# A change to a kernel

A Trainium2 kernel in Tile. Each change is traced through the code before it is run; then its result is given, and at the end why.

## The inputs

From the reference program:

~~~python
D_MODEL = 1024
BATCH = 1
SEQ = 512
DEPTH = 2
GRID_W = 64
CTX_LEN = 256
ATTN_BLOCK = 128
ROPE_BASE = 10000.0
RMS_EPS = 1e-6
DIFF_HEADS = 4
DIFF_HEAD_DIM = 64
NA_HEADS = 8
NA_HEAD_DIM = 64
NA_WIN_ROWS_MAX = 8
NA_WIN_COLS = 16
MLA_HEADS = 8
MLA_Q_RANK = 256
MLA_KV_RANK = 128
MLA_NOPE_DIM = 64
MLA_ROPE_DIM = 32
MLA_V_DIM = 64
RET_HEADS = 4
RET_QK_DIM = 64
RET_V_DIM = 128
RET_CHUNK = 128
N_EXPERTS = 16
EC_CAPACITY_FACTOR = 2
EXPERT_FF = 1024
DIFF_WIDTH = DIFF_HEADS * 2 * DIFF_HEAD_DIM
NA_WIDTH = NA_HEADS * NA_HEAD_DIM
EVEN_IN = 3 * DIFF_WIDTH + 3 * NA_WIDTH
EVEN_OUT = DIFF_WIDTH + NA_WIDTH
MLA_QK_DIM = MLA_NOPE_DIM + MLA_ROPE_DIM
MLA_WIDTH = MLA_HEADS * MLA_V_DIM
RET_QK_WIDTH = RET_HEADS * RET_QK_DIM
RET_V_WIDTH = RET_HEADS * RET_V_DIM
ODD_IN = MLA_Q_RANK + MLA_KV_RANK + MLA_ROPE_DIM + 2 * RET_QK_WIDTH + 2 * RET_V_WIDTH
ODD_OUT = MLA_WIDTH + RET_V_WIDTH
N_EVEN = (DEPTH + 1) // 2
N_ODD = DEPTH // 2
~~~

The reference program's inputs, by name, type and shape:

~~~text
x: float32 [1, 512, 1024]
c: float32 [1, 1024]
ctx: float32 [1, 256, 1024]
c_ctx: float32 [1024]
ada_w: float32 [2, 1024, 6144]
ada_b: float32 [2, 6144]
norm_mix: float32 [2, 1024]
norm_ffn: float32 [2, 1024]
final_norm: float32 [1024]
even_w_in: float32 [1, 1024, 3072]
even_w_out: float32 [1, 1024, 1024]
diff_lambda: float32 [1, 4, 64]
diff_subln: float32 [1, 128]
na_rpb: float32 [1, 8, 15, 31]
odd_w_in: float32 [1, 1024, 1952]
odd_w_out: float32 [1, 1024, 1024]
mla_q_norm: float32 [1, 256]
mla_w_uq: float32 [1, 256, 768]
mla_kv_norm: float32 [1, 128]
mla_w_ukv: float32 [1, 128, 1024]
ret_decay_logit: float32 [1, 2, 4]
moe_router: float32 [2, 1024, 16]
moe_w1: float32 [2, 16, 1024, 1024]
moe_w3: float32 [2, 16, 1024, 1024]
moe_w2: float32 [2, 16, 1024, 1024]
~~~

## The kernel

This version passes the check below. Parts that the changes do not touch are left out, as marked.

~~~python
import math
from collections import deque
from contextlib import ExitStack
from itertools import islice
import numpy as np
import concourse.bass as bass
import concourse.tile as tile
from concourse import mybir
F32 = mybir.dt.float32
F32R = mybir.dt.float32r
U32 = mybir.dt.uint32
I32 = mybir.dt.int32
AF = mybir.ActivationFunctionType
OP = mybir.AluOpType
AX = mybir.AxisListType
# ... lines 16 to 20 left out
NE = 16
EPS = 1e-6
# ... lines 23 to 28 left out
NA_LAG = 2
# ... lines 30 to 33 left out
def _host_constants():
    f = np.float32
    c = {}
    c["ident"] = np.eye(128, dtype=f)
# ... lines 38 to 51 left out
    for kind, (c0, b) in enumerate(((0, 0), (16, 8), (48, 32))):
        cq = c0 + np.arange(128) // 8
        ck = b + np.arange(256) // 8
        st = np.clip(cq - 8, 0, 48)
        ok = (ck[None] >= st[:, None]) & (ck[None] < st[:, None] + 16)
        m[:, kind] = np.where(ok, 0.0, -1e30)
    c["namask"] = m
# ... lines 59 to 78 left out
def _host_arrays(inp):
# ... lines 80 to 110 left out
    a["moe_w1"] = g["moe_w1"]
    a["moe_w3"] = g["moe_w3"]
    a["moe_w2"] = g["moe_w2"]
    a.update(_host_constants())
# ... lines 115 to 121 stand in the diff
    with ExitStack() as root:
        perm = root.enter_context(tc.tile_pool(name="perm", bufs=1))
        dram = root.enter_context(tc.tile_pool(name="dram", bufs=1, space=DRAM))
        tri = root.enter_context(tc.tile_pool(name="tri", bufs=3, side="right", reuse_waits="tile"))
# ... lines 126 to 129 left out
        ident = perm.tile([P, P], F32, name="ident", tag="ident")
# ... lines 131 to 134 left out
        V.memset(eps, EPS)
# ... lines 136 to 139 left out
        V.tensor_scalar(subln, subln, SUB, None, op0=OP.mult)
# ... lines 141 to 144 left out
        rtile = {}
        def perm_rows(dr, i):
            ap = dr
            return bass.AP(ap.tensor, ap.offset + 16 * i * D, [[D, 16], [64 * D, 8], [1, D]])
# ... lines 149 to 165 stand in the diff
            br = wps[0].tile([P, 512], F32, name="adab", tag="br", bufs=1)
            bsrc = a["ada_b"][0:1, 0:2048]
            for h in range(2):
                S.dma_start(br[64 * h:64 * h + 64, :], bass.AP(bsrc.tensor, bsrc.offset + 512 * h, [[1024, 2], [0, 32], [1, 512]]))
            ps = pp.tile([P, 512], F32, name="ps_ada", tag="pv", bufs=1)
            ws = []
            for n in range(8):
                h, j = n // 4, n % 4
                w = wps[n % 4 // 2].tile([P, 2, 2, 512], F32, name="w_ada", tag="w")
                for kk in range(2):
                    src = a["ada_w"][0, (2 * j + kk) * P:(2 * j + kk + 1) * P, :]
                    ada_ins[7] = Y.dma_start(w[:, kk], bass.AP(src.tensor, src.offset + 512 * h, [[6 * D, P], [1024, 2], [1, 512]]))
                between(n)
                ws.append(w)
                if n >= 4 - 1 and j == 3:
                    hp = slice(64 * h, 64 * h + 64)
                    for k in range(8):
                        for m in range(2):
                            r = 64 * h + 32 * m
                            T.matmul(ps[r:r + 32, :], csil[:, k, :], ws[4 * h + k // 2][:, k % 2, m, :], start=(k == 0), stop=(k == 7))
                    row = sm.tile([P, 512], F32, name="mrow", tag="t2k", bufs=T2K)
                    V.tensor_tensor(row[hp], ps[hp], br[hp], op=OP.add)
                    pt = pp.tile([P, 4, P], F32, name="ps_adat", tag="tr", bufs=1)
                    for c4 in range(4):
                        T.transpose(pt[:, c4, 0:64], row[hp, c4 * P:(c4 + 1) * P], ident[hp, hp])
# ... lines 191 to 193 left out
                    for v in range(2):
                        ada_ins[8] = V.scalar_tensor_tensor(Asc[0][0][:, v, ks], modT[0][:, 1, v, ks], 1.0, norm_t[:, 0, ks], op0=OP.add, op1=OP.mult)
                    yield
        def ada(l, g, csil, wp, pp, sm):
            def load(k):
                w = wp.tile([P, 2048], F32, name="w_ada", tag="w")
                Y.dma_start(w, a["ada_w"][l, k * P:(k + 1) * P, g * 2048:(g + 1) * 2048])
                return w
            br = wp.tile([P, 512], F32, name="adab", tag="br", bufs=1)
            bsrc = a["ada_b"][l:l + 1, g * 2048:(g + 1) * 2048]
            S.dma_start(br, bass.AP(bsrc.tensor, bsrc.offset, [[512, 4], [0, 32], [1, 512]]))
            depth = 2
            ws = deque(load(k) for k in range(depth))
            yield
            ps = pp.tile([P, 512], F32, name="ps_ada", tag="mm")
            for k in range(8):
                w = ws.popleft()
                for j in range(4):
# ... lines 212 to 218 stand in the diff
            yield
            pt = pp.tile([P, 4, P], F32, name="ps_adat", tag="mm")
            for c4 in range(4):
                T.transpose(pt[:, c4, :], row[:, c4 * P:(c4 + 1) * P], ident)
            for c4 in range(4):
                src = pt[:, c4, :].rearrange("p (jh jl q) -> p jh jl q", jh=2, jl=2)[:, :, :, 0:2]
                dst = modT[l][:, 2 * g:2 * g + 2, :, c4::4].rearrange("p m v jl -> p m jl v")
                V.tensor_copy(dst, src)
            for s in range(2):
                if 1 + 3 * s in (2 * g, 2 * g + 1):
                    for v in range(2):
                        V.scalar_tensor_tensor(Asc[l][s][:, v, :], modT[l][:, 1 + 3 * s, v, :], 1.0, norm_t[:, 2 * s + l, :], op0=OP.add, op1=OP.mult)
            if g:
                for half in range(2):
                    j = 2 * (g - 1) + half
                    G.dma_start(garow[l][g - 1, :, half * 512:(half + 1) * 512], row[32 * j:32 * j + 2, :])
        def rstd_pow(dst, ssq, n):
            G.tensor_scalar(dst, ssq, 1.0 / n, EPS, op0=OP.mult, op1=OP.add)
            G.tensor_tensor(dst, dst, mhalf[:, :dst.shape[1]], op=OP.pow)
        def rstd_cols(dst, ssq, n):
            S.activation(dst, ssq, AF.Sqrt, bias=eps[:dst.shape[0]], scale=1.0 / n)
            V.reciprocal(dst, dst)
        def softmax_route(aff, nt, sm):
            mx = sm.tile([P, 4], F32, name="r_mx", tag="r_mx")[:, :nt]
            V.tensor_reduce(mx, aff, op=OP.max, axis=AX.X)
            V.tensor_tensor(aff, aff, mx.unsqueeze(2).to_broadcast([P, nt, 16]), op=OP.subtract)
            S.activation(aff, aff, AF.Exp)
            V.tensor_reduce(mx, aff, op=OP.add, axis=AX.X)
            V.reciprocal(mx, mx)
            V.tensor_tensor(aff, aff, mx.unsqueeze(2).to_broadcast([P, nt, 16]), op=OP.mult)
        def topk(affT, n, cap, vals, idx, sm):
            work = [sm.tile([16, 256], F32, name="tk_w", tag="tk_w")[:, :n] for _ in range(2)]
            iu = sm.tile([16, 64], U32, name="tk_i", tag="tk_i")[:, :cap]
            cur, late = affT, None
            for r in range(cap // 8):
                s = slice(8 * r, 8 * r + 8)
                V.max(vals[:, s], cur)
                if late is not None:
                    V.max_index(*late)
                late = iu[:, s], vals[:, s], cur
# ... lines 259 to 261 left out
            V.max_index(*late)
            V.tensor_copy(idx, iu)
        def load_unit(wp, wu, w_ap, c0, n, c1=None):
            m = n + (0 if c1 is None else 32)
            if n > P:
                u = [wu.tile([P, 8, m], F32R, name="wh", tag="wu") for _ in range(2)]
            else:
                t = wu.tile([P, 2, 8, n], F32R, name="wu", tag="wu")
                u = [t[:, 0], t[:, 1]]
            for c in range(0, m, P):
# ... lines 272 to 274 left out
                Y.dma_start(w, w_ap[:, src:src + b].rearrange("(k p) n -> p k n", p=P))
                split(u[0][:, :, c:c + b], u[1][:, :, c:c + b], w)
            return u
        def split(hi, lo, src):
            S.copy(hi, src)
# ... lines 280 to 292 left out
        def load_wout(name, pool, tag, ws, n):
            for q in range(len(ws), len(ws) + n):
                w = pool.tile([P, 2, D], F32, name="w_out", tag=tag)
                Y.dma_start(w, a[name][q * 256:(q + 1) * 256, :].rearrange("(k p) n -> p k n", p=P))
                ws.append(w)
        def split_wout(ws, order, slots, r):
# ... lines 299 to 302 left out
            for n, q in enumerate(order):
                wh = new("woh")
                for k in range(2):
                    S.copy(wh[:, k, :], ws[q][:, k, :])
                    yield
# ... lines 308 to 312 left out
        def pre0():
# ... lines 314 to 316 left out
            wu = st.enter_context(tc.tile_pool(name="p0u", bufs=4, reuse_waits="tile"))
# ... lines 318 to 331 left out
            with tc.tile_pool(name="p0q", bufs=2, space=PSUM, reuse_waits="tile") as pp, \
                    tc.tile_pool(name="p0o", bufs=1, side="right", reuse_waits="tile") as xo, \
                    tc.tile_pool(name="p0t", bufs=2, side="right", reuse_waits="tile") as sm:
# ... lines 335 to 341 left out
                out_phase(0, lambda i, j: cats[i // 2][:, j, :, i % 2 * P:i % 2 * P + P], parts, sp, xres, rows, xo, sm, pp, lambda: wl.ahead(NW[0][0] + 7, Y))
            return st, wl
        def mix0(st, st_h, wu, stage):
            hx = st_h.enter_context(tc.tile_pool(name="p0h", bufs=1, side="right", reuse_waits="tile"))
            pp = st.enter_context(tc.tile_pool(name="p0p", bufs=2, space=PSUM, reuse_waits="tile"))
            wp = st.enter_context(tc.tile_pool(name="p0w", bufs=2, reuse_waits="tile"))
            lo = st.enter_context(tc.tile_pool(name="p0a", bufs=1, reuse_waits="tile"))
            bp = st.enter_context(tc.tile_pool(name="p0b", bufs=1, reuse_waits="tile"))
            sm = st.enter_context(tc.tile_pool(name="p0s", bufs=2, reuse_waits="tile"))
            st_a = ExitStack()
            aw = st_a.enter_context(tc.tile_pool(name="p0aw", bufs=2, reuse_waits="tile"))
            csil = lo.tile([P, 8, 32], F32, name="csil", tag="csil")
            S.dma_start(csil, a["cp"])
            S.dma_start(ident, a["ident"])
            S.dma_start(norm_t, a["norm_t"])
            S.activation(csil, csil, AF.Silu)
# ... lines 358 to 360 left out
            xb = [wu.tile([P, 2, D], F32, name=f"xb{n}", tag="wu") for n in range(2)]
# ... lines 362 to 365 left out
            for h in range(4):
                if h == 1:
                    jobs += [("v", 1024, 256, "vv", 0), ("v", 1280, 256, "vv", 1)]
                jobs += [("q", 128 * h, P, "d", h), ("k", 512 + 128 * h, P, "d", h)]
            jobs += [("q", 1536, P, "n", 0), ("k", 2048, P, "n", 0), ("v", 2560, 256, "nv", 0), ("v", 2816, 256, "nv", 1)]
            for h in range(1, 4):
                jobs += [("q", 1536 + 128 * h, P, "n", h), ("k", 2048 + 128 * h, P, "n", h)]
            units, qk, cur = {}, {}, [0]
            rope_of = {}
            nvt = {}
            def prep(n):
                if n < len(jobs) and n not in units:
                    units[n] = load_unit(wp, wu, a["even_w_in"], jobs[n][1], jobs[n][2])
            def between(n):
                if n < 3:
                    for i in (2 * n, 2 * n + 1):
                        Y.dma_start(xt[i], perm_rows(a["x"], i) if i < 4 else a["ctx"][(i - 4) * P:(i - 3) * P, :])
                if n == UNIT0:
                    prep(0)
            with tc.tile_pool(name="p0ax", bufs=2, reuse_waits="tile") as ax:
                first = ada_first(csil, [aw, ax], pp, sm, between)
                for g in range(2):
# ... lines 388 to 394 left out
                    for k in range(4 * g, 4 * g + 4):
                        pt = pp.tile([P, 8, P], F32, name="ps_h", tag="S")
                        for i in range(6):
                            T.transpose(pt[:, i, :], xt[i][:, k * P:(k + 1) * P], ident)
                        for v, (n0, n1) in enumerate(((0, 512), (512, 768))):
                            h = sm.tile([P, 512], F32, name="h32", tag="t2k", bufs=T2K)[:, :n1 - n0]
                            A1, B1 = Asc[0][0][:, v, k:k + 1], modT[0][:, 0, v, k:k + 1]
                            act = S.activation(h, pt[:, n0 // P:n1 // P, :].rearrange("p a b -> p (a b)"), AF.Identity, bias=B1, scale=A1)
                            if k == 4 and v == 0:
                                behind = act
                            V.tensor_copy(hh[:, k, n0:n1], h)
                            (V if k % 2 else G).tensor_tensor(hl[:, k, n0:n1], h, hh[:, k, n0:n1].bitcast(F32), op=OP.subtract)
            after = [tc.issue_after(x.ins) for x in (ada_ins[7], ada_ins[8], behind)]
            lam = lo.tile([P, 4, 64], F32, name="lam", tag="lam")
            G.dma_start(lam, a["diff_lambda"].to_broadcast([P, 256]).rearrange("p (a b) -> p a b", a=4))
            nlam = lo.tile([P, 4], F32, name="nlam", tag="nlam")
            V.tensor_tensor(lam[:, 0::2, :], lam[:, 0::2, :], lam[:, 1::2, :], op=OP.mult)
            V.tensor_reduce(nlam[:, 0:2], lam[:, 0::2, :], op=OP.add, axis=AX.X)
            S.activation(nlam[:, 0:2], nlam[:, 0:2], AF.Exp)
            V.tensor_tensor(nlam[:, 2:3], nlam[:, 1:2], nlam[:, 0:1], op=OP.subtract)
            V.tensor_scalar(nlam[:, 3:4], nlam[:, 2:3], -LAM_INIT, None, op0=OP.add)
            def proj_t(wt, dst, scale, rope):
                wh, wl = wt
# ... lines 418 to 424 stand in the diff
                    S.activation(raw, px, AF.Copy, scale=scale)
                    V.stream_shuffle(sh, raw, [(i + 16) % 32 for i in range(32)])
                    G.tensor_tensor(raw, raw, rope[:, 0, :], op=OP.mult)
                    V.tensor_tensor(sh, sh, rope[:, 1, :], op=OP.mult)
                    G.tensor_tensor(raw, raw, sh, op=OP.add)
                    split(dst[:, 0, 0:512], dst[:, 1, 0:512], raw)
                else:
                    split_ps(dst[:, 0, 0:512], dst[:, 1, 0:512], px, scale)
# ... lines 433 to 439 stand in the diff
                wh, wl = wt
                for i in range(6):
                    pv = pp.tile([P, 256], F32, name="ps_pv", tag="mm")
# ... lines 443 to 449 stand in the diff
                    else:
                        V.tensor_copy(dst[:, i, 256 * u:256 * u + 256], pv)
            vv = bp.tile([P, 6, 512], F32, name="vv", tag="big")
            cT = [tri.tile([P, 2, 4, 256], F32, name=f"cT{g}", tag="t") for g in range(3)]
            def job(n):
                kind, _, _, tgt, idx = jobs[n]
# ... lines 456 to 459 left out
                if kind == "v":
                    if tgt == "vv":
                        tgt = vv
                    if tgt == "nv":
                        if idx == 0:
                            nvt["nv"] = bp.tile([P, 6, 512], F32, name="nv", tag="big")
                        tgt = nvt["nv"]
                    yield from proj_v(units.pop(n), tgt, idx)
                else:
                    dst = bp.tile([P, 2, 768], F32R, name="qk_" + kind, tag="qk", bufs=NQK)
                    yield from proj_t(units.pop(n), dst, 0.125 if kind == "q" else 1.0, rope_of["r"] if tgt == "d" else None)
                    qk[kind, tgt, idx] = dst
            def dense(n):
                for _ in range(n):
                    fill.append(job(cur[0]))
                    cur[0] += 1
            with tc.tile_pool(name="p0d", bufs=2, reuse_waits="tile") as dp:
                rope = dp.tile([P, 2, LX], F32, name="rope0", tag="rope0", bufs=1)
                with after[0], after[1], after[2]:
# ... lines 479 to 497 stand in the diff
            namask = np_.tile([P, 3, 256], F32, name="namask", tag="namask", bufs=1)
            G.dma_start(namask, a["namask"])
            nvs = np_.tile([P, 3, 512], F32, name="nvs", tag="nvs", bufs=1)
            for j in range(3):
                G.dma_start(nvs[0:64, j, :], nv[64:128, j, :])
                G.dma_start(nvs[64:128, j, :], nv[0:64, j + 1, :])
            bt = [np_.tile([P, 2, 512], F32, name=f"bt{j}", tag=f"bt{j}", bufs=1) for j in range(2)]
# ... lines 505 to 516 stand in the diff
                        yield
# ... lines 518 to 524 stand in the diff
            return last
        fill = deque()
        fill2 = deque()
        turn = [0]
# ... lines 529 to 536 left out
        def run_fill(n):
            while n > 0:
                turn[0] += 1
                if turn[0] % 3 == 0:
                    step(fill2)
                elif step(fill):
                    n -= 1
                elif not step(fill2):
                    return
                else:
                    n -= 2
        def drain(both=False):
            while fill:
                run_fill(1)
            if both:
                while step(fill2):
                    pass
        def weave(units, n_a, n_b, n_c, lag=1):
            late = deque()
            for u in list(units) + [None] * lag:
                if u is not None:
                    u[0]()
                    run_fill(n_a)
                late.append(u)
                if len(late) > lag:
                    prev = late.popleft()
                    for b in prev[1]:
                        b()
# ... lines 565 to 570 stand in the diff
            au = dp.tile([P, 6, P], F32, name="au", tag="au", bufs=1)
            st = dp.tile([P, 6, 8], F32, name="dst", tag="dst")
            def unit(i):
                nk = 768 if i < 4 else 256
                k0 = 0 if i < 4 else 512
                n = nk // P
                qs = slice(i * P, (i + 1) * P)
                d = {}
                def A():
                    pr = []
# ... lines 581 to 588 stand in the diff
                        p = dp.tile([P, 768], F32, name="dp", tag="dp", bufs=3)
                        S.activation(p[:, :nk], ps[:, :nk], AF.Exp, bias=st[:, i, c:c + 1], accum_out=st[:, i, 2 + c:3 + c])
                        pr.append(p)
                    V.reciprocal(st[:, i, 4:5], st[:, i, 3:4])
                    V.scalar_tensor_tensor(st[:, i, 5:6], st[:, i, 4:5], st[:, i, 2:3], nlam[:, 3:4], op0=OP.mult, op1=OP.mult)
                    V.scalar_tensor_tensor(pr[0][:, :nk], pr[1][:, :nk], st[:, i, 5:6], pr[0][:, :nk], op0=OP.mult, op1=OP.add)
                    d["p"] = pr[0]
                    d["at"] = dp.tile([P, 6, P], F32, name="at", tag="at")
                def B(g0):
                    g1 = min(g0 + 4, n)
                    def f():
                        pt = tr_bank(pp)
                        for c in range(g0, g1):
                            T.transpose(pt[:, c - g0, :], d["p"][:, c * P:(c + 1) * P], ident)
                        if g0 == 0:
                            V.tensor_copy(d["at"][:, g0:g1, :], pt[:, :g1 - g0, :])
                        else:
                            S.copy(d["at"][:, g0:g1, :], pt[:, :g1 - g0, :])
                    return f
                def C():
                    po = pp.tile([P, P], F32, name="ps_o", tag="pv", bufs=1)
# ... lines 610 to 625 stand in the diff
                    pt = tr_bank(pp)
                    for i in range(g0, g1):
                        T.transpose(pt[:, i - g0, :], au[:, i, :], ident)
# ... lines 629 to 635 stand in the diff
                for _ in late.popleft():
                    pass
        BAND = (0, 64, 192, 256)
        OFF = (16, 8, 8, 0)
        KIND = (0, 1, 1, 2)
        def na_pair(hp, q, kk, nv, nvs, bt, cnt, namask, cT, pp, sm, np_):
            VT = ((nv, 0), (nvs, 0), (nvs, 1), (nv, 2))
            tz = np_.tile([P, 2, 384], F32, name="tz", tag="tz", bufs=1)
            G.dma_start(tz, a["rpb_u"][2 * hp:2 * hp + 2].rearrange("h p n -> p h n"))
            acc_ = {}
            def unit(i):
# ... lines 647 to 649 left out
                def A():
                    st = np_.tile([P, 2, 3], F32, name="nst", tag="nst", bufs=4)
                    ps = pp.tile([P, 2, 512], F32, name="ps_n", tag="S")
                    if i < 4:
                        if i != 2:
                            acc_["b"] = bt[cnt[0] % 2]
                            cnt[0] += 1
                            o8 = OFF[i] * 8
                            G.tensor_tensor(acc_["b"][:, :, 0:256], tz[:, :, o8:o8 + 256], namask[:, KIND[i], :].unsqueeze(1).to_broadcast([P, 2, 256]), op=OP.add)
                        b = acc_["b"]
                    qs = slice(i * P, (i + 1) * P)
                    for n0, k0 in ((0, BAND[i]), (256, 512)) if i < 4 else ((0, 512),):
                        mm3p([(ps[:, e, n0:n0 + 256], q[r, 0, qs], q[r, 1, qs], kk[r, 0, k0:k0 + 256], kk[r, 1, k0:k0 + 256]) for e, r in enumerate(HALF)])
                    if i >= 4:
                        V.tensor_reduce(st[:, :, 0], ps[:, :, 0:256], op=OP.max, axis=AX.X, negate=True)
                    d["sp"] = []
                    for e in range(2):
                        sp = np_.tile([P, 512], F32, name="nsp", tag="nsp", bufs=2 + 2 * NA_LAG)
                        if i < 4:
                            V.tensor_tensor_reduce(sp, ps[:, e, :], b[:, e, :], -1.0, 3e38, OP.add, OP.min, st[:, e, 0:1])
# ... lines 670 to 672 left out
                        d["sp"].append(sp)
                    V.reciprocal(st[:, :, 2], st[:, :, 1])
# ... lines 675 to 677 left out
                def B(e):
                    def f():
                        pt = tr_bank(pp)
                        for c in range(n):
                            T.transpose(pt[:, c, :], d["sp"][e][:, c * P:(c + 1) * P], ident)
# ... lines 683 to 685 left out
                        else:
                            S.copy(nt[:, :n, :], pt[:, :n, :])
                        d["nt"][e] = nt
                    return f
                def C():
# ... lines 691 to 694 left out
                    po, t0 = (acc_["x"], i) if i < 4 else (acc_["c"], i - 4)
                    for c in range(n):
                        for e in range(2):
                            h = 2 * hp + e
                            if i < 4:
                                vt, v0 = VT[i] if c < 2 else (nv, 2)
                            else:
                                vt, v0 = nv, 4
                            T.matmul(po[64 * e:64 * e + 64, t0 * P:(t0 + 1) * P], vt[:, v0 + c, h * 64:h * 64 + 64], d["nt"][e][:, c, :], start=(c == 0), stop=(c == n - 1))
                    if i == 3:
                        for g in range(2):
                            V.tensor_copy(cT[g][:, 1, hp, :], po[:, 256 * g:256 * g + 256])
# ... lines 707 to 713 stand in the diff
                    gidx=perm.tile([96, NE], I32, name="gidx", tag="gidx"),
                    gate=perm.tile([P, NE], F32, name="gate", tag="gate"),
                    gatc=perm.tile([64, NE], F32, name="gatc", tag="gatc"),
                    vals=perm.tile([16, 64], F32, name="tkvc", tag="tkvc"),
# ... lines 718 to 722 left out
        def load_g1(l, v, dst):
            S.dma_start(dst, garow[l][0, v:v + 1, :].to_broadcast([P, D]))
        def load_g2(l):
            if l:
                S.dma_start(rtile[1]["g2"].rearrange("p h n -> p (h n)"), garow[1][1, 0:1, :].to_broadcast([P, D]))
                return
            for v in range(2):
                n = 64 >> v
                for half in range(2):
                    S.dma_start(rtile[0]["g2"][n * half:n * half + n, v, :], garow[0][1, v:v + 1, half * 512:(half + 1) * 512].to_broadcast([n, 512]))
        def out_phase(l, cat, ws, sp, xres, rows, xo, sm, pp, early=None):
# ... lines 734 to 736 left out
            x1, xh, to, xT, xr, cs, ss, ra, cb, y = ({} for _ in range(10))
            def router_parts(v):
                ra[v], t = (xo.tile([P, 8, 16], F32, name=n, tag=f"{n}{v}") for n in ("ra", "rb"))
                cb[v] = xo.tile([P, 2, 16], F32, name="cb", tag=f"cb{v}")
                for dst, src in ((t, modT[l][:, 3, v, :]), (ra[v], Asc[l][1][:, v, :])):
                    G.tensor_tensor(dst, router[:, l], src.unsqueeze(2).to_broadcast([P, 8, 16]), op=OP.mult)
                V.tensor_reduce(cb[v][:, 0, :], t.rearrange("p k e -> p e k"), op=OP.add, axis=AX.X)
# ... lines 744 to 747 left out
            def csplit(i):
                cs[i] = [xo.tile([P, 8, P], F32R, name=n, tag=n, bufs=2) for n in ("ch", "cl")]
                for j in (1, 0) if l else (0, 1):
                    src, js = cat(i, j), slice(4 * j, 4 * j + 4)
                    S.copy(cs[i][0][:, js, :], src)
                    (G if j else V).tensor_tensor(cs[i][1][:, js, :], src, cs[i][0][:, js, :].bitcast(F32), op=OP.subtract)
            def mm(i, half):
# ... lines 755 to 757 left out
                def blocks(py, hs, n0, n1):
                    for n in range(n0, n1):
                        k = order[n]
                        mm3(py, cs[i][0][:, k, :], cs[i][1][:, k, :], ws[k][0][:, hs], ws[k][1][:, hs], n == 0, n == 7)
                if half == 0:
                    x1[i], xh[i], to[i] = rows(i)
                    ss[i] = sm.tile([P, 3], F32, name="ss", tag="ss", bufs=4)
                    y[i] = [pp.tile([P, 512], F32, name="ps_y", tag="mm", bufs=3) for _ in range(2 if i == nt - 1 else 1)]
# ... lines 766 to 772 left out
                elif i < nt - 1:
                    y[i].append(pp.tile([P, 512], F32, name="ps_y", tag="mm", bufs=3))
# ... lines 775 to 778 left out
                if v and not (i == nt - 1 and half):
                    S.copy(x1[i][:, hs], py)
# ... lines 781 to 783 left out
                (V if i == nt - 1 and half else G).tensor_tensor(x1[i][:, hs], x1[i][:, hs], xr[i][:, hs], op=OP.add)
                S.activation(xh[i][:, hs], x1[i][:, hs], AF.Square, accum_out=ss[i][:, half:half + 1])
            def stats(i):
                if to[i][0] is not None:
                    (Y if i == nt - 1 else G).dma_start(to[i][0], x1[i])
                r = ss[i][:, 2:3]
                V.tensor_tensor(r, ss[i][:, 0:1], ss[i][:, 1:2], op=OP.add)
                rstd_cols(r, r, D)
            def normed(i):
# ... lines 793 to 796 left out
                (Y if i == nt - 1 else G).dma_start(to[i][1], xh[i])
            def tr(i, q):
# ... lines 799 to 801 left out
                for c in range(4):
                    k = 4 * q + c
                    T.transpose(pt[:, c, :], x1[i][:, k * P:(k + 1) * P], ident)
                (S.copy if q else V.tensor_copy)(xT[i][:, 4 * q:4 * q + 4, :], pt)
# ... lines 806 to 939 left out
        class Weights:
            def __init__(self, l, ring, drop=0):
                self.l, self.ring, self.pos, self.ready, self.drop = l, deque(ring), 0, {}, drop
# ... lines 943 to 960 left out
        def moe_common(l, st, mw, nv, T):
            wst, wl = mw
            st.enter_context(wst)
            if nv:
                wp2 = st.enter_context(tc.tile_pool(name=f"m{l}v", bufs=nv, reuse_waits="tile"))
# ... lines 966 to 1014 left out
        def moe0(mw, nv):
# ... lines 1016 to 1018 left out
            with ExitStack() as st:
# ... lines 1020 to 1036 left out
                class Down:
                    def __init__(self, e, hT):
                        self.e, self.hT, self.hTc = e, hT, None
# ... lines 1040 to 1131 left out
        def moe1(mw, xacc, iota, nv):
            rt = rtile[1]
            T = Pinned
            with ExitStack() as st:
# ... lines 1136 to 1219 left out
                np_ = NE // 2
# ... lines 1221 to 1246 left out
        def pre1(x2, rs2):
# ... lines 1248 to 1259 left out
            with tc.tile_pool(name="p1q", bufs=2, space=PSUM, reuse_waits="tile") as pp, \
                    tc.tile_pool(name="p1t", bufs=2, side="right", reuse_waits="tile") as sm, \
                    tc.tile_pool(name="p1o", bufs=1, side="right", reuse_waits="tile") as xo:
# ... lines 1263 to 1323 left out
        def project1(st, pp, t, x2, rs2):
            hx = st.enter_context(tc.tile_pool(name="p1h", bufs=1, side="right", reuse_waits="tile"))
            wu = st.enter_context(tc.tile_pool(name="p1u", bufs=4, side="right", reuse_waits="tile"))
            wp = st.enter_context(tc.tile_pool(name="p1w", bufs=2, side="right", reuse_waits="tile"))
# ... lines 1328 to 1331 left out
            units = {}
# ... lines 1333 to 1342 left out
            def transpose(g):
                v = g // 2
                for i in (2 * g, 2 * g + 1):
                    V.tensor_scalar(dg[:, i, :], ident, rs2[:, i, 2:3], None, op0=OP.mult)
                for k2 in range(0, 8, 2):
                    pt = pp.tile([P, 2, 2, P], F32, name="ps_h", tag="mm")
                    for k in (k2, k2 + 1):
                        for i in range(2):
                            T.matmul(pt[:, k - k2, i, :], x2[2 * g + i][:, k * P:(k + 1) * P], dg[:, 2 * g + i, :], start=True, stop=True)
                    for k in (k2, k2 + 1):
                        cols = slice(256 * g, 256 * g + 256)
                        h = sm.tile([P, 256], F32, name="h32", tag="h32", bufs=4)
                        A1, B1 = Asc[1][0][:, v, k:k + 1], modT[1][:, 0, v, k:k + 1]
                        S.activation(h, pt[:, k - k2].rearrange("p a b -> p (a b)"), AF.Identity, bias=B1, scale=A1)
                        V.tensor_copy(hh[:, k, cols], h)
                        (G if k % 2 else V).tensor_tensor(hl[:, k, cols], h, hh[:, k, cols].bitcast(F32), op=OP.subtract)
# ... lines 1359 to 1379 left out
            for n in range(3):
# ... lines 1381 to 1385 left out
                raws.append(sm.tile([P, 768], F32, name="lraw", tag="lraw", bufs=3)[:, :w])
                sqs.append(sm.tile([P, 768], F32, name="lsq", tag="lsq", bufs=3)[:, :w])
# ... lines 1388 to 1425 left out
        def attend1(pp, t, lg, cmT, extra):
            cqT, ckT, krT, uq, ukv, rq1 = (t[n] for n in ("cqT", "ckT", "krT", "uq", "ukv", "rope1"))
            rqT, rkT, rv, rg = (t[n] for n in ("rqT", "rkT", "rv", "rg"))
            with ExitStack() as st:
# ... lines 1430 to 1476 left out
                def retain(h):
# ... lines 1478 to 1486 left out
                    hp, r0 = h // 2, 64 * (h % 2)
# ... lines 1488 to 1499 left out
                    po = pp.tile([P, 512], F32, name="ps_ro", tag="mm")
# ... lines 1501 to 1532 left out
                drain()
                dump("cmT0", cmT[0])
                dump("cmT1", cmT[1])
        def mla_pair(b, q, kk, mv, cmT, pp, ap):
            po = pp.tile([P, 512], F32, name="ps_o", tag="pv", bufs=1)
            def unit(i):
                d = {}
                def A():
                    st = ap.tile([P, 2, 4], F32, name="mst", tag="mst", bufs=4)
                    d["p"] = []
                    for e in range(2):
                        ps = pp.tile([P, 1024], F32, name="ps_s", tag="S")
                        for n0, n1 in ((0, 512), (512, 768)):
                            T.matmul(ps[:, n0:n1], q[e][:, i * P:(i + 1) * P], kk[e][:, n0:n1], start=True, stop=True)
                        V.tensor_reduce(st[:, e, 0:1], ps[:, :768], op=OP.max, axis=AX.X, negate=True)
                        p = ap.tile([P, 768], F32, name="mp", tag="mp", bufs=2 + 2 * MLA_W[3])
                        S.activation(p, ps[:, :768], AF.Exp, bias=st[:, e, 0:1], accum_out=st[:, e, 1:2])
                        d["p"].append(p)
                    V.reciprocal(st[:, :, 2], st[:, :, 1])
                    for e in range(2):
                        V.tensor_scalar(d["p"][e], d["p"][e], st[:, e, 2:3], None, op0=OP.mult)
                    d["at"] = ap.tile([P, 12, P], F32, name="mat", tag="mat", bufs=1)
                def B(g):
                    def f():
                        pt = pp.tile([P, 4, P], F32, name="ps_tr", tag="tr", bufs=1)
                        for c in range(4):
                            e, n = divmod(4 * g + c, 6)
                            T.transpose(pt[:, c, :], d["p"][e][:, n * P:(n + 1) * P], ident)
                        (V.tensor_copy if g == 1 else S.copy)(d["at"][:, 4 * g:4 * g + 4, :], pt)
                    return f
                def C():
                    for c in range(6):
                        for e in range(2):
                            h = 2 * b + e
                            T.matmul(po[64 * e:64 * e + 64, i * P:(i + 1) * P], mv[:, c, h * 64:h * 64 + 64], d["at"][:, 6 * e + c, :], start=(c == 0), stop=(c == 5))
                    if i == 3:
                        S.copy(cmT[:, b, :], po)
                return A, [B(g) for g in range(3)], C
# ... lines 1571 to 1586 left out
~~~

## The check

Each version is built for the chip and then run in the instruction-level simulator with its race detector on. The run must end, and the outputs must be finite and agree with the reference within bounds. A version can fail by a data race, a semaphore race, a deadlock, NaN or inf, wrong values, a read of memory that it has not written, or a refusal by the build. The simulator fills memory that was never written with NaN and refuses most reads of bytes that still belong to an earlier tile. Tile gives a tile its slot at its first write; tiles of one tag take their slots in the order in which the code first writes them, while other ready work may be reordered; a deadlock over slots is found when the kernel is built.

## Change 1, to the kernel above

~~~diff
--- before.py
+++ after.py
@@ -115,7 +115,7 @@
     return {n: np.ascontiguousarray(v) for n, v in a.items()}
 def _build(tc, a, out, dump=None, upto=99):
     nc = tc.nc
-    V, S, G, T, Y = nc.vector, nc.scalar, nc.gpsimd, nc.tensor, nc.sync
+    V, S, G, Y = nc.vector, nc.scalar, nc.gpsimd, nc.sync
     P = 128
     if dump is None:
         dump = lambda name, ap: None
@@ -149,17 +149,18 @@
         class Pinned:
             @staticmethod
             def matmul(*args, **kw):
-                return tc.keep_in_program_order(T.matmul(*args, **kw))
+                return tc.keep_in_program_order(nc.tensor.matmul(*args, **kw))
             @staticmethod
             def transpose(*args, **kw):
-                return tc.keep_in_program_order(T.transpose(*args, **kw))
-        class Pinned:
+                return tc.keep_in_program_order(nc.tensor.transpose(*args, **kw))
+        class T:
+            pin = False
             @staticmethod
             def matmul(*args, **kw):
-                return tc.keep_in_program_order(T.matmul(*args, **kw))
+                return (Pinned if T.pin else nc.tensor).matmul(*args, **kw)
             @staticmethod
             def transpose(*args, **kw):
-                return tc.keep_in_program_order(T.transpose(*args, **kw))
+                return (Pinned if T.pin else nc.tensor).transpose(*args, **kw)
         garow = [dram.tile([2, 2, D], F32, name=f"garow{l}", tag=f"garow{l}") for l in range(2)]
         ada_ins = {}
         def ada_first(csil, wps, pp, sm, between):
@@ -212,7 +213,8 @@
                     T.matmul(ps[32 * j:32 * j + 32, :], csil[:, k, :], w[:, j * 512:(j + 1) * 512], start=(k == 0), stop=(k == 7))
                 if k + depth < 8:
                     ws.append(load(k + depth))
-                yield
+                if k % 2:
+                    yield
             row = sm.tile([P, 512], F32, name="mrow", tag="t2k", bufs=T2K)
             V.tensor_tensor(row, ps, br, op=OP.add)
             yield
@@ -418,7 +420,8 @@
                 px = pp.tile([P, 512], F32, name="ps_px", tag="mm")
                 for k in range(8):
                     mm3(px, wh[:, k], wl[:, k], hh[:, k, 0:512], hl[:, k, 0:512], k == 0, k == 7)
-                    yield
+                    if k % 2:
+                        yield
                 if rope is not None:
                     raw = sm.tile([P, 512], F32, name="raw", tag="t2k", bufs=T2K)
                     sh = sm.tile([P, 512], F32, name="sh", tag="t2k", bufs=T2K)
@@ -433,7 +436,7 @@
                 pc = pp.tile([P, 256], F32, name="ps_pc", tag="mm")
                 for k in range(8):
                     mm3(pc, wh[:, k], wl[:, k], hh[:, k, 512:768], hl[:, k, 512:768], k == 0, k == 7)
-                    if k % 2:
+                    if k % 4 == 3:
                         yield
                 split_ps(dst[:, 0, 512:768], dst[:, 1, 512:768], pc, scale)
             def proj_v(wt, dst, u):
@@ -443,7 +446,7 @@
                     t = slice(i * P, (i + 1) * P)
                     for k in range(8):
                         mm3(pv, hh[:, k, t], hl[:, k, t], wh[:, k, :], wl[:, k, :], k == 0, k == 7)
-                        if k % 2:
+                        if k % 4 == 3:
                             yield
                     if i % 2:
                         S.copy(dst[:, i, 256 * u:256 * u + 256], pv)
@@ -479,19 +482,25 @@
                     Y.dma_start(rope, a["rope0"])
                     prep(1)
                 rope_of["r"] = rope
+                T.pin = True
+                for g in ((0, 1), (0, 2), (1, 0), (1, 1), (1, 2)):
+                    fill2.append(ada(*g, csil, aw, pp, sm))
                 dense(4)
                 drain()
+                pipe = Pipe(1, 2)
                 for h in range(4):
                     dense(2)
-                    for g in (((0, 1),), ((0, 2),), ((1, 0),), ((1, 1), (1, 2)))[h]:
-                        fill2.append(ada(*g, csil, aw, pp, sm))
-                    diff_head(h, qk["q", "d", h], qk["k", "d", h], vv, nlam, cT, pp, sm, dp)
+                    for i, u in enumerate(diff_head(h, qk["q", "d", h], qk["k", "d", h], vv, nlam, cT, pp, sm, dp)):
+                        if i == 4:
+                            run_late()
+                        pipe.push(u, 1, 1)
                     drain()
-                    run_late()
+                pipe.flush(0, 0)
             for g in range(3):
                 dump(f"caT{g}", cT[g][:, 0])
             dense(2)
             drain(True)
+            run_late()
             st_a.close()
             np_ = st.enter_context(tc.tile_pool(name="p0n", bufs=2, reuse_waits="tile"))
             nv = nvt["nv"]
@@ -505,12 +514,14 @@
             for b in bt:
                 G.memset(b[:, :, 256:512], 0.0)
             cnt = [0]
+            pipe = Pipe(2, 3)
             def pair(hp):
-                na_pair(hp, qk["q", "n", hp], qk["k", "n", hp], nv, nvs, bt, cnt, namask, cT, pp, sm, np_)
-                drain()
+                for u in na_pair(hp, qk["q", "n", hp], qk["k", "n", hp], nv, nvs, bt, cnt, namask, cT, pp, sm, np_):
+                    pipe.push(u, 0, 2)
             for hp in range(3):
                 dense(2)
                 pair(hp)
+                drain()
             def last(extra):
                 def later():
                     for _ in range(10):
@@ -518,7 +529,9 @@
                     yield from extra
                 fill.append(later())
                 pair(3)
+                pipe.flush(0, 2)
                 drain(True)
+                T.pin = False
                 for g in range(3):
                     dump(f"cnT{g}", cT[g][:, 1])
                 return cT
@@ -565,6 +578,26 @@
                         run_fill(n_b)
                     prev[2]()
                     run_fill(n_c)
+        class Pipe:
+            def __init__(self, lag_b, lag_c):
+                self.lags, self.units = (lag_b, lag_c), []
+            def push(self, u, n_a, n_c):
+                self.units.append(u)
+                if u is not None:
+                    u[0]()
+                run_fill(n_a)
+                b, c = (self.units[-1 - n] if len(self.units) > n else None for n in self.lags)
+                if b is not None:
+                    b[1][0]()
+                if c is not None:
+                    c[2]()
+                if b is not None:
+                    for x in b[1][1:]:
+                        x()
+                run_fill(n_c)
+            def flush(self, n_a, n_c):
+                for _ in range(self.lags[1]):
+                    self.push(None, n_a, n_c)
         def tr_bank(pp):
             return pp.tile([P, 4, P], F32, name="ps_tr", tag="tr", bufs=1)
         def diff_head(h, q, kk, vv, nlam, cT, pp, sm, dp):
@@ -581,8 +614,6 @@
                     pss = [pp.tile([P, 1024], F32, name="ps_s", tag="S") for _ in range(2)]
                     for n0 in range(0, nk, 512):
                         n1 = min(n0 + 512, nk)
-                        if n0:
-                            run_fill(1)
                         mm3p([(pss[c][:, n0:n1], q[r, 0, qs], q[r, 1, qs], kk[r, 0, k0 + n0:k0 + n1], kk[r, 1, k0 + n0:k0 + n1]) for c, r in enumerate(HALF)])
                     for c, ps in enumerate(pss):
                         V.tensor_reduce(st[:, i, c:c + 1], ps[:, :nk], op=OP.max, axis=AX.X, negate=True)
@@ -610,16 +641,19 @@
                     for c in range(n):
                         T.matmul(po, d["at"][:, c, :], vv[:, k0 // P + c, h * P:(h + 1) * P], start=(c == 0), stop=(c == n - 1))
                     S.copy(au[:, i, :], po)
+                    if i == 5:
+                        post()
                 return A, [B(g0) for g0 in range(0, n, 4)], C
-            weave([unit(i) for i in range(6)], 1, 1, 1)
-            aj = dp.tile([P, 6, P], F32, name="aj", tag="at")
-            G.tensor_tensor(aj, au, au, op=OP.mult)
-            V.tensor_reduce(st[:, :, 6], aj, op=OP.add, axis=AX.X)
-            V.scalar_tensor_tensor(st[:, :, 7], st[:, :, 2], EPS, st[:, :, 2], op0=OP.mult, op1=OP.mult)
-            V.scalar_tensor_tensor(st[:, :, 6], st[:, :, 6], 1.0 / P, st[:, :, 7], op0=OP.mult, op1=OP.add)
-            S.activation(st[:, :, 6], st[:, :, 6], AF.Sqrt)
-            V.reciprocal(st[:, :, 6], st[:, :, 6])
-            G.tensor_tensor(au, au, st[:, :, 6].unsqueeze(2).to_broadcast([P, 6, P]), op=OP.mult)
+            def post():
+                aj = dp.tile([P, 6, P], F32, name="aj", tag="at")
+                G.tensor_tensor(aj, au, au, op=OP.mult)
+                V.tensor_reduce(st[:, :, 6], aj, op=OP.add, axis=AX.X)
+                V.scalar_tensor_tensor(st[:, :, 7], st[:, :, 2], EPS, st[:, :, 2], op0=OP.mult, op1=OP.mult)
+                V.scalar_tensor_tensor(st[:, :, 6], st[:, :, 6], 1.0 / P, st[:, :, 7], op0=OP.mult, op1=OP.add)
+                S.activation(st[:, :, 6], st[:, :, 6], AF.Sqrt)
+                V.reciprocal(st[:, :, 6], st[:, :, 6])
+                G.tensor_tensor(au, au, st[:, :, 6].unsqueeze(2).to_broadcast([P, 6, P]), op=OP.mult)
+                late.append(tail())
             def tail():
                 yield
                 for g0, g1 in ((0, 4), (4, 6)):
@@ -629,7 +663,7 @@
                     for g in range(g0 // 2, g1 // 2):
                         V.tensor_scalar(cT[g][:, 0, h, :], pt[:, 2 * g - g0:2 * g - g0 + 2, :].rearrange("p a b -> p (a b)"), subln, None, op0=OP.mult)
                     yield
-            late.append(tail())
+            return [unit(i) for i in range(6)]
         late = deque()
         def run_late():
             while late:
@@ -707,7 +741,7 @@
                     if i == 5:
                         S.copy(cT[2][:, 1, hp, :], po)
                 return A, [B(0), B(1)], C
-            weave([unit(i) for i in range(6)], 2, 1, 0, NA_LAG)
+            return [unit(i) for i in range(6)]
         def make_route_tiles(l):
             if l == 0:
                 rtile[0] = dict(
~~~

### Trace

1. Hunks in order.
- `T` stops being the engine and becomes a class with `pin`. `Pinned` now calls `nc.tensor`.
- `ada`, `proj_t` and `proj_v` yield half as often, with no change in data.
- All five `ada` generators join `fill2` before `dense(4)`. `T.pin = True` is set there and goes back to False in `last`.
- The diff heads run through `Pipe(1, 2)`. `run_late()` stands at `i == 4` of each head and once after `drain(True)`.
- The NA pairs run through `Pipe(2, 3)`.
- `Pipe` is new. A `run_fill(1)` in `A` goes.
- The tail of `diff_head` becomes `post()`, called in `C` of unit 5. It uses tags `at`, `au`, `dst`.
- `diff_head` and `na_pair` now return their units.

2. Names. `T.pin` is looked up when `matmul` runs, and `T` is then the class in `_build`'s scope. `Pinned.matmul` reaches `nc.tensor` directly, so nothing recurses. `Pipe`, `late` and `fill2` are bound in `_build` before `mix0` is called, if the call stands after the definitions, as its use of `weave` already required. `post` is defined inside `diff_head` after `unit`, but is called only later. The names close.

3. `Pipe(1, 2)` by hand. `push` runs `A` of the new unit, `B[0]` of the unit one back, `C` of the unit two back, then the rest of `B`.
- Head 0: push 0 runs A0. Push 1 runs A1, B0. Push 2 runs A2, B1[0], C0, B1 rest. Push 5 runs A5, B4, C3.
- Head 1 (primes mark its units): push 0 runs A0', B5, C4. Push 1 runs A1', B0'[0], C5, then `post()` of head 0. Push 2 runs A2', B1'[0], C0'. Push 3 runs A3', B2'[0], C1'. Then `run_late()` runs at `i == 4`, and push 4 runs C2'.
- The flush makes two None pushes: B5 with C4, then C5. No unit is lost.

4. Tag `dp`, `bufs=3`. During A(i), `pr[0]` of unit i-1 is still unread by its B, and two new tiles are written. That makes three. `pr[1]` ends with the `scalar_tensor_tensor`, and `pr[0]` of unit i-1 ends in the same push. Three slots are enough.

5. Tag `at`, two slots by the pool's `bufs=2`. When B(i)[0] writes its tile, only unit i-1's tile is pending, since C(i-2) ran a push earlier. At the head boundary the first writes go at5, at0', aj, at1'. `aj` follows C5, so it can have at5's slot. at1' can have `aj`'s slot once the `tensor_reduce` has read it. Even if at1' had to wait for C0', its transposes write PSUM and do not need `at`, so PE can go on to C0'. No cycle here.

6. Tag `dst`, `bufs=2`. Head 0's `st` is read until `post` in head 1's push 1, while head 1's `st` is written from push 0. Two are live, and head 2's comes long after `post` of head 0. This closes.

7. Tag `au`: `au = dp.tile([P, 6, P], F32, name="au", tag="au", bufs=1)`. One slot serves all heads. Its first write in a head is `S.copy(au[:, i, :], po)` in C0. Its last reader is the tail's `T.transpose(pt[:, i - g0, :], au[:, i, :], ident)`. Does the old tail precede the new C0'?
- Old order: `diff_head` finished its weave, and `run_late()` came before the next head, so the tail preceded C0'.
- New order: C0' is in push 2 of head 1, and the tail of head 0 is emitted by `run_late()` only before push 4. No printed call in between empties `late`: `drain` and `run_fill` take from `fill` and `fill2`. Lines 529 to 536, with `step`, are left out, but `step` is given its deque.
- So head 1's `au` waits for transposes that stand two pushes later.

8. Could reordering save it? Tile may reorder ready work, so the tail's transposes would have to run ahead on PE. The chain:
- `S.copy(au'[:, 0, :], po)` of C0' waits for head 0's `au` to be released.
- `po` has `tag="pv", bufs=1`. C1' in push 3 starts with a matmul into a new `po`, which needs the bank that C0's copy has not yet read out.
- The tail's transposes of head 0's `au` go through `T.transpose` after C1'. `T.pin` is True from before `dense(4)`, so both go through `keep_in_program_order`, which holds the transposes behind C1' on TensorE.
- `au` is released only after those transposes.

The cycle is: copy of C0' → tail transposes → C1' matmul → copy of C0'. No timing enters it. The Trainium skill does not describe `keep_in_program_order`; its name and its use here give the edge. Its engine queue facts also say that matmuls start and complete in program order, so a late hardware reorder does not undo it.

9. Does head 0 meet it earlier? At head 0's `i == 4`, `late` is empty and `au` has no former tile. Head 1 is the first place, and heads 2 and 3 repeat it.

10. The last tail. Head 3's `run_late()` stands at the outer indentation, after the `with` of `p0d` has closed, yet reads `au` of that pool. The pool `p0n` opens only later. Whether the builder refuses an access after a pool's exit, or lets the release follow the last accessor, is not printed, so this remains open and second.

11. `vv` and `nv` share tag `big`. Twelve jobs (4 + 8) run by the end of the heads: four diff q/k pairs, two `vv`, and q and k of NA pair 0. `nv` is written by the `dense(2)` after the flush, and C5 of head 3 comes before that. No inverted order.

12. `Pipe(2, 3)`. `nsp` has `2 + 2 * NA_LAG` = 6 slots. A(i) with units i-1 and i-2 unread is six tiles, and B(i-2) follows in the same push. `flush` makes three None pushes, ending with C5. `tz` is read only in `A`, before the next pair's DMA in program order. The slots of `nt` and the tile in `acc_["x"]` are on left-out lines.

13. Fill work. Coarser yields keep each mm3 chain's start and stop flags. The five `ada` runs are drained by `drain(True)` before `st_a.close()`. Nothing else fails here.

14. Weighing. The `au` inversion with the pinned PE order and the single `pv` bank is a cycle on every schedule, and slot deadlocks are found at build. The closed-pool read could come first only if the builder checks it. Forecast: the build should report a deadlock over the `au` slot in head 1.

Verdict before the run: it deadlocks (chance of passing: 5 in 100).

### Result

The version deadlocked.

~~~text
DeadlockException: Deadlock detected!
Tile au_1432 (needed by I-1621, InstTensorCopy from kernel.py::643) is waiting for a slot of tag 'au' (without tag= or offset=, a tile's tag is its name) of pool 'p0d' (bufs=1); all of that tag's slots are held by au_1024.
Tile wu_2287 (needed by I-2290, InstTensorCopy from kernel.py::281) is waiting for a slot of tag 'wu' (without tag= or offset=, a tile's tag is its name) of pool 'p0u' (bufs=4); all of that tag's slots are held by wu_1460, wu_1677, wu_1899, wu_2099.
Tile ps_o_1696 (needed by I-1697, InstMatmult from kernel.py::152) is waiting for a slot of tag 'pv' of pool 'p0p' (bufs=1); all of that tag's slots are held by ps_o_1614.
Tile w_ada_1747 (needed by I-1748, InstDMACopy from kernel.py::201) is waiting for a slot of tag 'w' of pool 'p0aw' (bufs=2); all of that tag's slots are held by w_ada_1667, w_ada_1673.
Tile w_in_2473 (needed by I-2474, InstDMACopy from kernel.py::277) is waiting for a slot of tag 'wi' of pool 'p0w' (bufs=2); all of that tag's slots are held by w_in_2288, w_in_2469.
If the tiles on a line above must be live at the same time, raise bufs= for their tag or give some of them another tag.
  line 1617, in kernel: with tile.TileContext(nc) as tc:
~~~

## Trying a fix

Steps 7 and 8 found it: au_1432, wanted by the copy at line 643, waits on au_1024; ps_o_1696 waits on ps_o_1614, the `pv` edge. The tail must precede push 2. Step 10's `run_late()` also belongs inside `p0d`, before the `caT` dumps.

~~~diff
--- before.py
+++ after.py
@@ -492,14 +492,14 @@
                     dense(2)
                     for i, u in enumerate(diff_head(h, qk["q", "d", h], qk["k", "d", h], vv, nlam, cT, pp, sm, dp)):
-                        if i == 4:
+                        if i == 2:
                             run_late()
                         pipe.push(u, 1, 1)
                     drain()
                 pipe.flush(0, 0)
+                run_late()
             for g in range(3):
                 dump(f"caT{g}", cT[g][:, 0])
             dense(2)
             drain(True)
-            run_late()
             st_a.close()
             np_ = st.enter_context(tc.tile_pool(name="p0n", bufs=2, reuse_waits="tile"))
~~~

Head 0's `post()` runs in push 1 of head 1, so `late` is filled before `i == 2`, and the tail's transposes now precede C0' and its copy. No slot is added. The tail takes the `tr` bank between finished uses. The remaining risk is a second fault on left-out lines, such as the `nt` slots of the NA pairs, or a race or wrong value never reached before. Chance of passing: 85 in 100.

The patched version passed the check.

The run confirms that the patched version passes the check, not on a chip, where it was not run. The patch cures the fault. "The tail must precede push 2" is too strong: by step 8's chain, only C1' in push 3 closes the cycle, so emission before push 3 likely breaks it too; not run. The tail gives up two pushes of room after `post()`. Moving head 3's `run_late()` was not tested alone.

## Why change 1 failed

The rule that decides is the one stated with the check: a tile gets its slot at its first write, and a deadlock over slots is found at build. With one slot, the old tile's last reader must be able to run without the new tile's first write. Before the change, `run_late()` followed each head's `weave` and preceded the next head's first write of `au`, so the tail's transposes never stood behind C1 of the next head.

On a chip. The build stops while the instructions are being ordered, so no program exists and nothing reaches a chip.

The trace in hindsight. The forecast was right, and steps 7 and 8 decided it. Step 8's program-order edge was read from the name `keep_in_program_order`, whose body is not printed; the result fits it.

Step 10's doubt stays unsettled by the runs shown: the build stopped on the slots first, and the patched version has head 3's `run_late()` inside `p0d`. Step 7 rested partly on `step`, in left-out lines, and step 12 left `nt` and `acc_["x"]` open; the patched version leaves `na_pair` and `Pipe` as they are and passes.

To carry over. When a pipeline is carried across loop iterations, list for each tag, whatever its `bufs`, where the last reader of the tile that gives up its slot is emitted and where the tile that takes the slot is first written. A reader emitted after that write deadlocks only if something it must follow waits for the write. Here the deferred `tail()` reader came after the next head's first `au` write and behind C1', which waits for that write through the single `pv` bank, on a TensorE stream pinned to program order.
